# A change to a kernel

A Trainium2 kernel in Tile. Each change is traced through the code before it is run; then its result is given, and at the end why.

## The inputs

From the reference program:

~~~python
D_MODEL = 1024
BATCH = 1
SEQ = 256
DEPTH = 1
N_HEADS = 16
HEAD_DIM = D_MODEL // N_HEADS
ATTN_WIDTH = N_HEADS * HEAD_DIM
CONV_CHANNELS = D_MODEL
CONV_WIDTH = 31
MOBA_BLOCK = 256
MOBA_TOPK = 3
Q_CHUNK = 32
D_FF = 2816
EPS = 1e-6
NEG_INF = -1e30
IN_COLS = 2 * CONV_CHANNELS + 3 * ATTN_WIDTH + 2 * D_MODEL
SPLITS = (
    CONV_CHANNELS,
    2 * CONV_CHANNELS,
    2 * CONV_CHANNELS + ATTN_WIDTH,
    2 * CONV_CHANNELS + 2 * ATTN_WIDTH,
    2 * CONV_CHANNELS + 3 * ATTN_WIDTH,
    2 * CONV_CHANNELS + 3 * ATTN_WIDTH + D_MODEL,
)
kernel_name = 'hybrid_conformer_conv_moba_block'
_drawn_inputs = setup_inputs
def setup_inputs(seed: int = 0) -> dict:
    key = jax.random.key(seed)
    ks = jax.random.split(key, 20)
    L = DEPTH
    f32 = jnp.float32
    def normal(k, shape, fan_in):
        return jax.random.normal(k, shape, f32) * (fan_in ** -0.5)
    def gain(k, n):
        return 1.0 + 0.02 * jax.random.normal(k, (L, n), f32)
    def bias(k, n):
        return 0.02 * jax.random.normal(k, (L, n), f32)
    return {
        'x': jax.random.normal(ks[0], (BATCH, SEQ, D_MODEL), f32),
        'ffn1_norm': gain(ks[1], D_MODEL),
        'ffn1_w_gate': normal(ks[2], (L, D_MODEL, D_FF), D_MODEL),
        'ffn1_w_up': normal(ks[3], (L, D_MODEL, D_FF), D_MODEL),
        'ffn1_w_down': normal(ks[4], (L, D_FF, D_MODEL), D_FF),
        'mix_norm': gain(ks[5], D_MODEL),
        'w_in': normal(ks[6], (L, D_MODEL, IN_COLS), D_MODEL),
        'conv_dw': normal(ks[7], (L, CONV_WIDTH, CONV_CHANNELS), CONV_WIDTH),
        'conv_dw_bias': bias(ks[8], CONV_CHANNELS),
        'conv_ln_gain': gain(ks[9], CONV_CHANNELS),
        'conv_ln_bias': bias(ks[10], CONV_CHANNELS),
        'w_conv_proj': normal(ks[11], (L, CONV_CHANNELS, D_MODEL), CONV_CHANNELS),
        'q_norm': gain(ks[12], HEAD_DIM),
        'k_norm': gain(ks[13], HEAD_DIM),
        'w_attn_proj': normal(ks[14], (L, ATTN_WIDTH, D_MODEL), ATTN_WIDTH),
        'w_out': normal(ks[15], (L, D_MODEL, D_MODEL), D_MODEL),
        'ffn2_norm': gain(ks[16], D_MODEL),
        'ffn2_w_gate': normal(ks[17], (L, D_MODEL, D_FF), D_MODEL),
        'ffn2_w_up': normal(ks[18], (L, D_MODEL, D_FF), D_MODEL),
        'ffn2_w_down': normal(ks[19], (L, D_FF, D_MODEL), D_FF),
    }
def setup_inputs(seed=0):
    import zlib
    import numpy as np
    out = dict(_drawn_inputs(seed))
    spreads = {}
    factors = {'ffn1_norm': 6.046,
     'mix_norm': 6.681,
     'conv_dw_bias': 34.64,
     'conv_ln_gain': 170.547,
     'conv_ln_bias': 174.702,
     'q_norm': 24.936,
     'k_norm': 22.616,
     'ffn2_norm': 28.535}
    for name, (base, spread) in spreads.items():
        noise = np.random.default_rng([zlib.crc32(name.encode()), seed]).standard_normal(out[name].shape)
        drawn = base * np.exp(spread * noise) if base else spread * noise
        out[name] = jnp.asarray(drawn.astype(out[name].dtype))
    for name, factor in factors.items():
        out[name] = (out[name] * factor).astype(out[name].dtype)
    return out
~~~

## The kernel

This version passes the check below.

~~~python
from contextlib import nullcontext
import numpy as np
import concourse.bacc as bacc
import concourse.bass as bass
import concourse.tile as tile
from concourse import mybir
from concourse.bass_utils import run_bass_kernel_spmd
from concourse.masks import make_causal_mask, make_identity
F32 = mybir.dt.float32
F32R = mybir.dt.float32r
AF = mybir.ActivationFunctionType
ALU = mybir.AluOpType
AX = mybir.AxisListType
P = 128
S = 256
D = 1024
KD = D // P
FF = 2816
KF = FF // P
H = 16
HD = 64
TAPS = 31
EPS = 1e-6
NEG = -1e30
CH = 512
C_GM, C_G2, C_QN, C_KN = 0, 8, 16, 17
C_CB, C_LG, C_LB, C_DW = 18, 26, 34, 42
C_ALL = C_DW + KD * TAPS
KP = 2
RAW_BUFS, HI_BUFS, LO_BUFS = 5, 5, 5
B8_BUFS = 12
SIDE = 1.0, 1.6
PUMP = 3, 3, 3, 4
POOL_LO = 1.0
WARM = 8
LATER = 2
class Build:
    def __init__(self, nc, tc, io, pools):
        self.nc, self.tc, self.io = nc, tc, io
        self.const, self.wp, self.b8p, self.tmp, self.ps = pools
        self.bg = []
        self.share = 0.0
        self.credit = 0.0
        self.side = 0.0
        self.anchor = None
        self.later = []
    def big(self, name, dt=F32):
        return self.b8p.tile([P, 2048], dt, tag="b8", name=name)
    def acc(self):
        return self.ps.tile([P, CH], F32, tag="acc", name="acc", bufs=3)
    def cv(self):
        return self.ps.tile([P, CH], F32, tag="cv", name="cv", bufs=1)
    def tr(self):
        return self.ps.tile([P, CH], F32, tag="tr", name="tr", bufs=2)
    def tr2(self):
        return self.ps.tile([P, 2 * CH], F32, tag="tr2", name="tr2", bufs=1)
    def pump(self, n=1):
        self.credit += n
        with nullcontext():
            while self.credit >= 1 and self.bg:
                try:
                    next(self.bg[0])
                    self.credit -= 1
                except StopIteration:
                    self.bg.pop(0)
        if not self.bg:
            self.credit = 0
    def drain(self):
        while self.bg:
            self.pump(1000)
    def flush(self):
        todo, self.later = self.later, []
        for f in todo:
            f()
    def split(self, raw, hi, lo, pool_lo):
        nc = self.nc
        nc.scalar.copy(hi, raw)
        eng = nc.gpsimd if pool_lo else nc.vector
        ins = eng.tensor_tensor(lo, raw, hi.bitcast(F32), ALU.subtract)
        if not pool_lo:
            self.anchor = ins
    def gemm_first(self, x0, w0, rest, hT):
        nc = self.nc
        acc = [self.cv(), self.tr()]
        hTh, hTl = hT
        ah, al = self.parts(*hT)
        for k in range(KD):
            raw = self.wp.tile([P, KP * CH], F32, tag="raw", name="raw", bufs=RAW_BUFS)
            hi = self.wp.tile([P, KP * CH], F32R, tag="hi", name="hi", bufs=HI_BUFS)
            lo = self.wp.tile([P, KP * CH], F32R, tag="lo", name="lo", bufs=LO_BUFS)
            if k == 0:
                nc.sync.dma_start(x0, self.io["x0"])
                nc.sync.dma_start(raw[:, :CH], w0)
                xk = x0[:, KD:]
            else:
                self.last_dma = nc.sync.dma_start(raw[:, : CH + S], rest[:, k - 1, :])
                xk = raw[:, CH : CH + S]
            g = x0[:, k : k + 1]
            sl = slice(k * S, (k + 1) * S)
            nc.scalar.activation(hTh[:, sl], xk, AF.Copy, scale=g)
            nc.vector.scalar_tensor_tensor(
                hTl[:, sl], xk, g, hTh[:, sl].bitcast(F32), ALU.mult, ALU.subtract
            )
            self.split(raw[:, :CH], hi[:, :CH], lo[:, :CH], False)
            for t in range(2):
                o, st, sp = acc[t], k == 0, k == KD - 1
                nc.tensor.matmul(o, ah(k, t), hi[:, :CH], start=st, stop=False)
                nc.tensor.matmul(o, ah(k, t), lo[:, :CH], start=False, stop=False)
                nc.tensor.matmul(o, al(k, t), hi[:, :CH], start=False, stop=sp)
        return acc
    def gemm(self, w, c, n, kt, ah, al, pump=0, pool=0.0, split_k=None, side=None):
        nc = self.nc
        acc = [self.acc(), self.acc()]
        k0 = 0
        npiece = 0
        sizes = list(split_k) if split_k else []
        while sum(sizes) < kt:
            sizes.append(min(KP, kt - sum(sizes)))
        for kp in sizes:
            raw = self.wp.tile([P, KP * CH], F32, tag="raw", name="raw", bufs=RAW_BUFS)
            hi = self.wp.tile([P, KP * CH], F32R, tag="hi", name="hi", bufs=HI_BUFS)
            lo = self.wp.tile([P, KP * CH], F32R, tag="lo", name="lo", bufs=LO_BUFS)
            self.last_dma = nc.sync.dma_start(
                raw[:, : kp * n].rearrange("p (k n) -> p k n", n=n), w(c, k0, kp)
            )
            self.share += pool
            pool_lo = self.share >= 1.0
            if pool_lo:
                self.share -= 1.0
            self.split(raw[:, : kp * n], hi[:, : kp * n], lo[:, : kp * n], pool_lo)
            for t in range(2):
                o = acc[t][:, :n]
                for j in range(kp):
                    k = k0 + j
                    wh, wl = hi[:, j * n : (j + 1) * n], lo[:, j * n : (j + 1) * n]
                    st, sp = k == 0, k == kt - 1
                    nc.tensor.matmul(o, ah(k, t), wh, start=st, stop=False)
                    nc.tensor.matmul(o, ah(k, t), wl, start=False, stop=False)
                    nc.tensor.matmul(o, al(k, t), wh, start=False, stop=sp)
            k0 += kp
            npiece += 1
            if npiece == LATER:
                self.flush()
            if side is not None:
                self.side += side[1]
                while self.side >= 1:
                    self.side -= 1
                    next(side[0], None)
            self.pump(pump)
        return acc
    def rsqrt_mean(self, ss, n, width):
        nc = self.nc
        ms = self.tmp.tile([P, width], F32, tag=f"ms{width}", name="ms", bufs=2)
        nc.scalar.activation(ms, ss, AF.Copy, bias=EPS, scale=1.0 / n)
        r = self.tmp.tile([P, width], F32, tag=f"rs{width}", name="rs", bufs=4)
        nc.gpsimd.tensor_tensor(r, ms, self.neghalf[:, :width], ALU.pow)
        return r
    def sum_squares(self, x, ss, t, c):
        junk = self.tmp.tile([P, CH], F32, tag="junk", name="junk", bufs=2)
        self.nc.scalar.activation(
            junk, x[:, t * D + c * CH : t * D + (c + 1) * CH], AF.Square,
            accum_out=ss[:, c * 2 + t : c * 2 + t + 1],
        )
    def rms(self, ss):
        s2 = self.tmp.tile([P, 2], F32, tag="ss2", name="ss2", bufs=2)
        self.nc.vector.tensor_tensor(s2, ss[:, 0:2], ss[:, 2:4], ALU.add)
        return self.rsqrt_mean(s2, D, 2)
    def to_T(self, src, hi, lo, k0, n, gain=None):
        nc = self.nc
        ps = self.tr2() if n > 2 else self.tr()
        for j in range(n):
            for t in range(2):
                nc.tensor.transpose(
                    ps[:, j * S + t * P : j * S + (t + 1) * P], src(t, j), self.ident
                )
        return self.split_T(ps, hi, lo, k0, n, gain)
    def split_T(self, ps, hi, lo, k0, nk, gain):
        nc = self.nc
        if gain is None:
            h = hi[:, k0 * S : (k0 + nk) * S]
            ins = nc.scalar.copy(h, ps[:, : nk * S])
            nc.vector.tensor_tensor(
                lo[:, k0 * S : (k0 + nk) * S], ps[:, : nk * S], h.bitcast(F32), ALU.subtract
            )
            return ins
        for j in range(nk):
            g = self.cst[:, gain + k0 + j : gain + k0 + j + 1]
            h = hi[:, (k0 + j) * S : (k0 + j + 1) * S]
            p = ps[:, j * S : (j + 1) * S]
            nc.scalar.activation(h, p, AF.Copy, scale=g)
            nc.vector.scalar_tensor_tensor(
                lo[:, (k0 + j) * S : (k0 + j + 1) * S], p, g, h.bitcast(F32),
                ALU.mult, ALU.subtract,
            )
    @staticmethod
    def parts(hi, lo):
        def ap(x):
            if isinstance(x, list):
                return lambda k, t: x[k // 8][:, (k % 8) * S + t * P : (k % 8) * S + (t + 1) * P]
            return lambda k, t: x[:, k * S + t * P : k * S + (t + 1) * P]
        return ap(hi), ap(lo)
    def ffn(self, wgu, wd, hT, rstd_of, x, emit, tail=None, first=None):
        nc = self.nc
        ah, al = self.parts(*hT)
        aTh = [self.big(f"aTh{i}", F32R) for i in range(3)]
        aTl = [self.big(f"aTl{i}", F32R) for i in range(3)]
        c = 0
        widths = [CH] * (FF // CH) + ([FF % CH] if FF % CH else [])
        off = 0
        rstd = None
        for i, n in enumerate(widths):
            last = i == len(widths) - 1
            if not last:
                if first is not None and i == 0:
                    g = first()
                else:
                    g = self.gemm(wgu, c, n, KD, ah, al)
                c += 1
                u = None
                if rstd is None:
                    if first is not None:
                        u = self.gemm(wgu, c, n, KD, ah, al)
                    rstd = rstd_of()
                sg = []
                for t in range(2):
                    s = self.tmp.tile([P, CH], F32, tag="sg", name="sg", bufs=3)
                    nc.scalar.activation(
                        s[:, :n], g[t][:, :n], AF.Silu, scale=rstd[:, t : t + 1]
                    )
                    sg.append(s)
                if u is None:
                    u = self.gemm(wgu, c, n, KD, ah, al)
                c += 1
                up = [u[t][:, :n] for t in range(2)]
            else:
                g = self.gemm(wgu, c, 2 * n, KD, ah, al)
                c += 1
                sg = []
                for t in range(2):
                    s = self.tmp.tile([P, CH], F32, tag="sg", name="sg", bufs=3)
                    nc.scalar.activation(
                        s[:, :n], g[t][:, :n], AF.Silu, scale=rstd[:, t : t + 1]
                    )
                    sg.append(s)
                up = [g[t][:, n : 2 * n] for t in range(2)]
            av = []
            for t in range(2):
                a = self.tmp.tile([P, CH], F32, tag="av", name="av", bufs=3)
                nc.vector.scalar_tensor_tensor(
                    a[:, :n], up[t], rstd[:, t : t + 1], sg[t][:, :n], ALU.mult, ALU.mult
                )
                av.append(a)
            def transp(av=av, off=off, n=n):
                k = off // P
                self.to_T(
                    lambda t, q: av[t][:, q * P : (q + 1) * P],
                    aTh[k // 8], aTl[k // 8], k % 8, n // P,
                )
            self.later.append(transp)
            off += n
        dh, dl = self.parts(aTh, aTl)
        for c in range(D // CH):
            acc = self.gemm(wd, c, CH, KF, dh, dl)
            for t in range(2):
                emit(t, c, acc[t])
            if tail:
                tail(c)
    def residual_T(self, x_new, ss, hi, lo, gain):
        def transp(c):
            self.to_T(
                lambda t, q: x_new[:, t * D + c * CH + q * P : t * D + c * CH + (q + 1) * P],
                hi, lo, c * 4, 4, gain,
            )
            for t in range(2):
                self.sum_squares(x_new, ss, t, c)
        def tail(c):
            self.later.append(lambda: transp(c))
        return tail
    def conv(self, uT, i):
        nc = self.nc
        cst = self.cst
        acc = self.cv()
        for j in range(TAPS - 1, -1, -1):
            sh = TAPS - 1 - j
            for q in range(2):
                c = 2 * i + q
                w = cst[:, C_DW + c * TAPS + j : C_DW + c * TAPS + j + 1]
                o = acc[:, q * S + sh : (q + 1) * S]
                u = uT[i][:, q * S : (q + 1) * S - sh]
                if sh == 0:
                    nc.vector.tensor_scalar(
                        o, u, w, cst[:, C_CB + c : C_CB + c + 1], ALU.mult, ALU.add
                    )
                else:
                    nc.vector.scalar_tensor_tensor(o, u, w, o, ALU.mult, ALU.add)
            yield 1
        nc.scalar.copy(uT[i], acc)
    def conv_norm(self, yT, ynat):
        nc = self.nc
        for t in range(2):
            for c0 in range(0, KD, 4):
                ps = self.tr()
                for q in range(4):
                    c = c0 + q
                    nc.tensor.transpose(
                        ps[:, q * P : (q + 1) * P],
                        yT[c // 2][:, (c % 2) * S + t * P : (c % 2) * S + (t + 1) * P],
                        self.ident,
                    )
                nc.scalar.copy(ynat[:, t * D + c0 * P : t * D + (c0 + 4) * P], ps)
                yield 1
            st = self.tmp.tile([P, 2, 6], F32, tag="bst", name="bst", bufs=2)
            for c in range(2):
                nc.vector.bn_stats(st[:, c, :], ynat[:, t * D + c * CH : t * D + (c + 1) * CH])
            mv = self.tmp.tile([P, 2], F32, tag="mv", name="mv", bufs=2)
            nc.vector.bn_aggr(mv, st)
            r = self.rsqrt_mean(mv[:, 1:2], 1, 1)
            yield 1
            for c in range(2):
                y = ynat[:, t * D + c * CH : t * D + (c + 1) * CH]
                nc.vector.tensor_scalar(y, y, mv[:, 0:1], r, ALU.subtract, ALU.mult)
            yield 1
    def conv_act(self, ynat, hi, lo, after):
        nc = self.nc
        cst = self.cst
        for c in range(0, KD, 2):
            ps = self.tr()
            for q in range(2):
                for t in range(2):
                    nc.tensor.transpose(
                        ps[:, q * S + t * P : q * S + (t + 1) * P],
                        ynat[:, t * D + (c + q) * P : t * D + (c + q + 1) * P], self.ident,
                    )
            z = self.tmp.tile([P, CH], F32, tag="junk", name="z", bufs=2)
            with self.tc.issue_after(after.ins):
                for q in range(2):
                    nc.scalar.activation(
                        z[:, q * S : (q + 1) * S], ps[:, q * S : (q + 1) * S], AF.Silu,
                        bias=cst[:, C_LB + c + q : C_LB + c + q + 1],
                        scale=cst[:, C_LG + c + q : C_LG + c + q + 1],
                    )
            h = hi[:, c * S : (c + 2) * S]
            nc.scalar.copy(h, z)
            nc.vector.tensor_tensor(lo[:, c * S : (c + 2) * S], z, h.bitcast(F32), ALU.subtract)
    def head_norm(self, acc, rstd, c, dst, gain, rq=None):
        nc = self.nc
        xs = []
        for t in range(2):
            r1 = rstd[:, t : t + 1]
            x = self.tmp.tile([P, CH], F32, tag="sg", name="hx", bufs=3)
            nc.scalar.activation(x, acc[t], AF.Copy, scale=r1)
            sq = self.tmp.tile([P, CH], F32, tag="junk", name="hsq", bufs=2)
            nc.scalar.activation(sq, acc[t], AF.Square, scale=r1)
            ss = self.tmp.tile([P, 8], F32, tag="hss", name="hss", bufs=2)
            nc.vector.tensor_reduce(
                ss, sq.rearrange("p (h d) -> p h d", d=HD), AX.X, ALU.add
            )
            if rq is not None:
                ms = self.tmp.tile([P, 8], F32, tag="ms8", name="ms", bufs=2)
                nc.scalar.activation(ms, ss, AF.Copy, bias=HD * EPS)
                nc.gpsimd.tensor_tensor(rq[:, :, t], ms, self.neghalf, ALU.pow)
                xs.append(x)
                continue
            r = self.rsqrt_mean(ss, HD, 8)
            xn = self.tmp.tile([P, CH], F32, tag="av", name="hxn", bufs=3)
            nc.vector.tensor_tensor(
                xn.rearrange("p (h d) -> p h d", d=HD),
                x.rearrange("p (h d) -> p h d", d=HD),
                r.unsqueeze(2).to_broadcast((P, 8, HD)), ALU.mult,
            )
            xs.append(xn)
        def transp():
            ps = self.tr2()
            for q in range(4):
                for t in range(2):
                    nc.tensor.transpose(
                        ps[:, q * S + t * P : q * S + (t + 1) * P],
                        xs[t][:, q * P : (q + 1) * P], self.ident,
                    )
            k = c * 4
            nc.scalar.activation(
                dst[:, k * S : (k + 4) * S], ps, AF.Copy, scale=self.cst[:, gain : gain + 1]
            )
        self.later.append(transp)
    def attention(self, qT, kT, v, oh, ol, rq):
        nc = self.nc
        state = {}
        def blk(q, t):
            o = q * 3 * P + t * P
            return slice(o, o + (t + 1) * P)
        def score(b):
            both = self.tr2()
            ps = [both[:, :CH], both[:, CH:]]
            for t in range(2):
                for q in range(2):
                    r = slice(q * HD, (q + 1) * HD)
                    nc.tensor.matmul(
                        ps[q][:, t * P : t * P + (t + 1) * P],
                        qT[r, b * S + t * P : b * S + (t + 1) * P],
                        kT[r, b * S : b * S + (t + 1) * P],
                        start=True, stop=True,
                    )
            pr = self.tmp.tile([P, 6 * P], F32, tag="pr", name="pr", bufs=2)
            mx = both[:, 3 * P : 3 * P + 4]
            nb = self.tmp.tile([P, 4], F32, tag="nb", name="nb", bufs=2)
            sums = self.tmp.tile([P, 4], F32, tag="sums", name="sums", bufs=2)
            for q in range(2):
                for t in range(2):
                    i = q * 2 + t
                    nc.vector.tensor_tensor_reduce(
                        pr[:, blk(q, t)], ps[q][:, t * P : t * P + (t + 1) * P],
                        self.mask[:, (1 - t) * P :], 1.0, NEG,
                        ALU.add, ALU.max, mx[:, i : i + 1],
                    )
            f = rq[b // 4].rearrange("p h t -> p (h t)")[:, (b % 4) * 4 : (b % 4) * 4 + 4]
            self.anchor = nc.vector.scalar_tensor_tensor(
                nb, mx, -1.0, f, ALU.mult, ALU.mult
            )
            for q in range(2):
                for t in range(2):
                    i = q * 2 + t
                    nc.scalar.activation(
                        pr[:, blk(q, t)], pr[:, blk(q, t)], AF.Exp, bias=nb[:, i : i + 1],
                        scale=f[:, i : i + 1], accum_out=sums[:, i : i + 1],
                    )
            rs = self.tmp.tile([P, 4], F32, tag="rsum", name="rsum", bufs=2)
            nc.vector.reciprocal(rs, sums)
            for q in range(2):
                for t in range(2):
                    i = q * 2 + t
                    nc.scalar.activation(
                        pr[:, blk(q, t)], pr[:, blk(q, t)], AF.Copy, scale=rs[:, i : i + 1]
                    )
            state[b] = pr
        def flip(b):
            pr = state[b]
            pT = self.tmp.tile([P, 6 * P], F32, tag="pT", name="pT", bufs=2)
            ps = self.tr2()
            for q in range(2):
                for i in range(3):
                    o = (q * 3 + i) * P
                    nc.tensor.transpose(
                        ps[:, q * CH + i * P : q * CH + (i + 1) * P], pr[:, o : o + P], self.ident
                    )
            nc.scalar.copy(
                pT.rearrange("p (q n) -> p q n", q=2),
                ps.rearrange("p (q n) -> p q n", q=2)[:, :, : 3 * P],
            )
            state[b] = pT
        def value(b):
            pT = state.pop(b)
            ps = self.tr()
            for kt in range(2):
                for q in range(2):
                    h = b * 2 + q
                    o = q * 3 * P + kt * 2 * P
                    n = (2 - kt) * P
                    nc.tensor.matmul(
                        ps[q * HD : (q + 1) * HD, kt * P : S],
                        v[:, kt * D + h * HD : kt * D + (h + 1) * HD],
                        pT[:, o : o + n],
                        start=kt == 0, stop=kt == 1, skip_group_check=True,
                    )
            self.last_att = self.split_T(ps, oh, ol, b, 1, None)
        NB = H // 2
        for b in range(NB + 1):
            if b < NB:
                score(b)
                yield 1
            if b > 0:
                flip(b - 1)
                yield 1
                value(b - 1)
                yield 1
    def run(self):
        nc, tc, io = self.nc, self.tc, self.io
        cst = self.cst = self.const.tile([P, C_ALL], F32, name="cst")
        x = self.big("x")
        hTh, hTl = self.big("hTh", F32R), self.big("hTl", F32R)
        def w_of(name, kt, first=0):
            t = io[name]
            def f(c, k0, kp):
                base = (c - first) * P * kt * CH
                a = t[base : base + P * kt * CH].rearrange("(p k n) -> p k n", p=P, n=CH)
                return a[:, k0 : k0 + kp, :]
            return f
        warm = self.const.tile([P, 1], F32, name="warm")
        nc.vector.memset(warm, 0.0)
        nc.scalar.activation(warm, warm, AF.Silu)
        idle = self.const.tile([P, P], F32, name="idle")
        nc.vector.memset(idle, 0.0)
        wps = self.tr()
        for _ in range(WARM):
            nc.tensor.matmul(wps[:, :P], idle, idle, start=True, stop=True)
        x0 = self.const.tile([P, KD + S], F32, name="x0")
        self.neghalf = self.const.tile([P, 8], F32, name="neghalf")
        nc.gpsimd.memset(self.neghalf, -0.5)
        self.ident = self.const.tile([P, P], F32, name="ident")
        make_identity(nc, self.ident)
        self.mask = self.const.tile([P, 2 * P], F32, name="mask")
        nc.gpsimd.memset(self.mask, 0.0)
        make_causal_mask(nc, self.mask[:, P:], mask_val=NEG)
        def ss_tile(name):
            return self.tmp.tile([P, 4], F32, tag="ss", name=name, bufs=2)
        def first():
            return self.gemm_first(
                x0, io["w1f"][: P * CH].rearrange("(p n) -> p n", n=CH),
                io["w1f"][P * CH :].rearrange("(p k n) -> p k n", p=P, n=CH + S), (hTh, hTl),
            )
        ss0 = ss_tile("ss0")
        def rstd_x():
            with tc.issue_after(self.last_dma.ins):
                nc.sync.dma_start(
                    x.rearrange("p (t d) -> p t d", t=2),
                    io["x"].rearrange("(t p) d -> p t d", p=P),
                )
                nc.sync.dma_start(cst, io["cst"])
            for t in range(2):
                for c in range(2):
                    self.sum_squares(x, ss0, t, c)
            return self.rms(ss0)
        x1 = self.big("x1")
        h1h, h1l = self.big("h1h", F32R), self.big("h1l", F32R)
        ss1 = ss_tile("ss1")
        def emit_into(dst, src):
            def emit(t, c, acc):
                sl = slice(t * D + c * CH, t * D + (c + 1) * CH)
                nc.vector.scalar_tensor_tensor(
                    dst[:, sl], acc, 0.5, src[:, sl], ALU.mult, ALU.add
                )
            return emit
        self.ffn(
            w_of("w1gu", KD, first=1), w_of("w1d", KF), (hTh, hTl), rstd_x, x, emit_into(x1, x),
            self.residual_T(x1, ss1, h1h, h1l, C_GM), first=first,
        )
        w_in = w_of("w_in", KD)
        mh, ml = self.parts(h1h, h1l)
        uT = [self.const.tile([P, 2 * S], F32, name=f"uT{i}") for i in range(KD // 2)]
        rstd = None
        ynat = self.const.tile([P, 2 * D], F32, name="ynat")
        for i in range(KD // 2):
            ba = self.gemm(w_in, i, CH, KD, mh, ml, pump=PUMP[0], pool=POOL_LO if i else 0)
            if rstd is None:
                rstd = self.rms(ss1)
            un = []
            for t in range(2):
                s = self.tmp.tile([P, CH], F32, tag="sg", name="sb", bufs=3)
                nc.scalar.activation(
                    s[:, :S], ba[t][:, :S], AF.Sigmoid, scale=rstd[:, t : t + 1]
                )
                u = self.tmp.tile([P, CH], F32, tag="av", name="un", bufs=3)
                nc.vector.scalar_tensor_tensor(
                    u[:, :S], ba[t][:, S:], rstd[:, t : t + 1], s[:, :S], ALU.mult, ALU.mult
                )
                un.append(u)
            def transp(i=i, un=un):
                ps = self.tr()
                for q in range(2):
                    for t in range(2):
                        nc.tensor.transpose(
                            ps[:, q * S + t * P : q * S + (t + 1) * P],
                            un[t][:, q * P : (q + 1) * P], self.ident,
                        )
                nc.scalar.copy(uT[i], ps)
                self.bg.append(self.conv(uT, i))
            self.later.append(transp)
        qT, kT, v = self.big("qT"), self.big("kT"), self.big("v")
        oh, ol = self.big("oh", F32R), self.big("ol", F32R)
        rq = [self.const.tile([P, 8, 2], F32, name=f"rq{c}") for c in range(2)]
        att = self.attention(qT, kT, v, oh, ol, rq)
        cn = 4
        for c in range(2):
            side = (att, SIDE[0]) if c else None
            for dst, gain in ((kT, C_KN), (qT, C_QN)):
                acc = self.gemm(w_in, cn, CH, KD, mh, ml, pump=PUMP[1], pool=POOL_LO, side=side)
                cn += 1
                self.head_norm(acc, rstd, c, dst, gain, rq[c] if gain == C_QN else None)
            acc = self.gemm(w_in, cn, CH, KD, mh, ml, pump=PUMP[1], pool=POOL_LO, side=side)
            cn += 1
            for t in range(2):
                nc.scalar.activation(
                    v[:, t * D + c * CH : t * D + (c + 1) * CH], acc[t], AF.Copy,
                    scale=rstd[:, t : t + 1],
                )
        gates = []
        for g in range(2):
            dst = self.big(f"gate{g}")
            gates.append(dst)
            for c in range(2):
                if g and c:
                    self.bg.append(self.conv_norm(uT, ynat))
                acc = self.gemm(
                    w_in, cn, CH, KD, mh, ml, pump=PUMP[2], pool=POOL_LO, side=(att, SIDE[1])
                )
                cn += 1
                for t in range(2):
                    nc.scalar.activation(
                        dst[:, t * D + c * CH : t * D + (c + 1) * CH], acc[t], AF.Copy,
                        scale=rstd[:, t : t + 1],
                    )
        for _ in att:
            pass
        u2h, u2l = self.big("u2h", F32R), self.big("u2l", F32R)
        gb, ga = gates
        ph, pl = self.parts(oh, ol)
        wb = w_of("w_attn", KD)
        with tc.issue_after(self.last_att.ins):
            for g in (gb, ga):
                for i in range(4):
                    sl = slice(i * CH, (i + 1) * CH)
                    last = nc.scalar.activation(g[:, sl], g[:, sl], AF.Sigmoid)
        for c in range(2):
            acc = self.gemm(wb, c, CH, KD, ph, pl, pump=PUMP[3], pool=POOL_LO)
            if c:
                self.drain()
                self.conv_act(ynat, u2h, u2l, last)
            for t in range(2):
                sl = slice(t * D + c * CH, t * D + (c + 1) * CH)
                nc.vector.tensor_tensor(gb[:, sl], acc[t], gb[:, sl], ALU.mult)
        mTh, mTl = self.big("mTh", F32R), self.big("mTl", F32R)
        ph, pl = self.parts(u2h, u2l)
        wa = w_of("w_conv", KD)
        for c in range(2):
            acc = self.gemm(wa, c, CH, KD, ph, pl)
            for t in range(2):
                sl = slice(t * D + c * CH, t * D + (c + 1) * CH)
                nc.vector.tensor_tensor(ga[:, sl], acc[t], ga[:, sl], ALU.mult)
                nc.vector.tensor_tensor(gb[:, sl], ga[:, sl], gb[:, sl], ALU.add)
            def transp(c=c):
                self.to_T(
                    lambda t, q: gb[:, t * D + c * CH + q * P : t * D + c * CH + (q + 1) * P],
                    mTh, mTl, c * 4, 4,
                )
            self.later.append(transp)
        x2 = self.big("x2")
        h2h, h2l = self.big("h2h", F32R), self.big("h2l", F32R)
        ss2 = ss_tile("ss2t")
        tail = self.residual_T(x2, ss2, h2h, h2l, C_G2)
        ph, pl = self.parts(mTh, mTl)
        wo = w_of("w_out", KD)
        for c in range(2):
            acc = self.gemm(wo, c, CH, KD, ph, pl)
            for t in range(2):
                sl = slice(t * D + c * CH, t * D + (c + 1) * CH)
                nc.vector.tensor_tensor(x2[:, sl], acc[t], x1[:, sl], ALU.add)
            tail(c)
        out = io["out"]
        def emit_out(t, c, acc):
            sl = slice(t * D + c * CH, t * D + (c + 1) * CH)
            o = self.tmp.tile([P, CH], F32, tag="sg", name="ot", bufs=3)
            for i in range(2):
                h = slice(i * S, (i + 1) * S)
                xs = x2[:, t * D + c * CH + i * S : t * D + c * CH + (i + 1) * S]
                nc.vector.scalar_tensor_tensor(o[:, h], acc[:, h], 0.5, xs, ALU.mult, ALU.add)
                nc.sync.dma_start(
                    out[t * P : (t + 1) * P, c * CH + i * S : c * CH + (i + 1) * S], o[:, h]
                )
        self.ffn(
            w_of("w2gu", KD), w_of("w2d", KF), (h2h, h2l), lambda: self.rms(ss2), x2, emit_out
        )
def _pack(cols, kt):
    return np.concatenate(
        [c.reshape(kt, P, c.shape[1]).transpose(1, 0, 2).reshape(-1) for c in cols]
    )
def _chunks(w):
    return [w[:, i : i + CH] for i in range(0, w.shape[1], CH)]
def _gate_up(g, u):
    cols = []
    for i in range(0, FF - FF % CH, CH):
        cols += [g[:, i : i + CH], u[:, i : i + CH]]
    r = FF - FF % CH
    cols.append(np.concatenate([g[:, r:], u[:, r:]], axis=1))
    return _pack(cols, KD)
def kernel(x, ffn1_norm, ffn1_w_gate, ffn1_w_up, ffn1_w_down, mix_norm, w_in,
           conv_dw, conv_dw_bias, conv_ln_gain, conv_ln_bias, w_conv_proj,
           q_norm, k_norm, w_attn_proj, w_out,
           ffn2_norm, ffn2_w_gate, ffn2_w_up, ffn2_w_down):
    x2d = np.asarray(x).reshape(S, D)
    def feat(v):
        return np.asarray(v).reshape(KD, P).T
    def head(v):
        return np.concatenate([np.asarray(v).reshape(HD)] * 2)[:, None]
    dw = np.asarray(conv_dw)[0].reshape(TAPS, KD, P).transpose(2, 1, 0).reshape(P, KD * TAPS)
    cst = np.ascontiguousarray(np.concatenate(
        [feat(mix_norm), feat(ffn2_norm), head(q_norm), head(k_norm),
         feat(conv_dw_bias), feat(conv_ln_gain), feat(conv_ln_bias), dw], axis=1))
    xT = np.ascontiguousarray(x2d.T.reshape(KD, P, S).transpose(1, 0, 2))
    gu1 = _gate_up(np.asarray(ffn1_w_gate)[0], np.asarray(ffn1_w_up)[0])
    w1 = gu1[: P * KD * CH].reshape(P, KD, CH)
    first = np.concatenate([w1[:, 1:], xT[:, 1:]], axis=2)
    wi = np.asarray(w_in)[0]
    sec = [wi[:, i * D : (i + 1) * D] for i in range(7)]
    ca, cb, q, k, v, ga, gb = [_chunks(s) for s in sec]
    ba = [
        np.concatenate([c[i // 2][:, h : h + S] for c in (cb, ca)], axis=1)
        for i in range(4) for h in [(i % 2) * S]
    ]
    order = [*ba, k[0], q[0], v[0], k[1], q[1], v[1], *gb, *ga]
    data = {
        "x": np.ascontiguousarray(x2d),
        "x0": np.ascontiguousarray(np.concatenate([feat(ffn1_norm), xT[:, 0]], axis=1)),
        "w1f": np.concatenate([w1[:, 0].reshape(-1), first.reshape(-1)]),
        "cst": cst,
        "w1gu": gu1[P * KD * CH :],
        "w1d": _pack(_chunks(np.asarray(ffn1_w_down)[0]), KF),
        "w_in": _pack(order, KD),
        "w_conv": _pack(_chunks(np.asarray(w_conv_proj)[0]), KD),
        "w_attn": _pack(_chunks(np.asarray(w_attn_proj)[0]), KD),
        "w_out": _pack(_chunks(np.asarray(w_out)[0]), KD),
        "w2gu": _gate_up(np.asarray(ffn2_w_gate)[0], np.asarray(ffn2_w_up)[0]),
        "w2d": _pack(_chunks(np.asarray(ffn2_w_down)[0]), KF),
    }
    nc = bacc.Bacc("TRN2", target_bir_lowering=False, num_devices=1)
    io = {n: nc.dram_tensor(n, a.shape, F32, kind="ExternalInput").ap() for n, a in data.items()}
    io["out"] = nc.dram_tensor("out", (S, D), F32, kind="ExternalOutput").ap()
    with tile.TileContext(nc, schedule_with_timeline_sim=True) as tc:
        with (
            tc.tile_pool(name="const", bufs=1) as const,
            tc.tile_pool(name="wp", bufs=1) as wp,
            tc.tile_pool(name="b8p", bufs=B8_BUFS) as b8p,
            tc.tile_pool(name="tmp", bufs=2) as tmp,
            tc.tile_pool(name="ps", bufs=1, space=bass.MemoryType.PSUM) as ps,
        ):
            Build(nc, tc, io, (const, wp, b8p, tmp, ps)).run()
    res = run_bass_kernel_spmd(nc, [data], core_ids=[0])
    return res.results[0]["out"].reshape(1, S, D)
~~~

## The check

Each version is built for the chip and then run in the instruction-level simulator with its race detector on. The run must end, and the outputs must be finite and agree with the reference within bounds. A version can fail by a data race, a semaphore race, a deadlock, NaN or inf, wrong values, a read of memory that it has not written, or a refusal by the build. The simulator fills memory that was never written with NaN and refuses most reads of bytes that still belong to an earlier tile. Tile gives a tile its slot at its first write; tiles of one tag take their slots in the order in which the code first writes them, while other ready work may be reordered; a deadlock over slots is found when the kernel is built. The race detector takes semaphore waits and drains, with what follows from them, as order. Queue order serves between TensorE's matmuls and transposes, except in the row-tile case below; on another engine it does not order a compute instruction's write after an earlier compute instruction's read, whatever the distance. It also counts as data races, when nothing orders them, two engines on one PSUM bank and 32-partition quadrant, reads included; two matmuls from different row tiles of one tiling mode into one bank and quadrant; and two Pool instructions in which different Q7 cores both read or both write the same 16 partitions, the cores being counted from each operand's start partition. A wait on an engine's compute instruction covers its earlier compute instructions. Most reads of SBUF or PSUM bytes last written under another tensor's name are refused, padding included.

## Change 1, to the kernel above

~~~diff
--- before.py
+++ after.py
@@ -29,8 +29,13 @@
 KP = 2
 RAW_BUFS, HI_BUFS, LO_BUFS = 5, 5, 5
 B8_BUFS = 12
-SIDE = 1.0, 1.6
-PUMP = 3, 3, 3, 4
+W_IN = [
+    ("u", 0), ("u", 1), ("k", 0), ("q", 0), ("v", 0), ("u", 2), ("k", 1), ("q", 1), ("v", 1),
+    ("u", 3), ("b", 0), ("b", 1), ("a", 0), ("a", 1),
+]
+SIDE = [0] * 5 + [0.75] * 4 + [0.95] * 5
+NORM_AT = "a", 0
+PUMP = 3.5, 4
 POOL_LO = 1.0
 WARM = 8
 LATER = 2
@@ -49,11 +54,9 @@
     def acc(self):
         return self.ps.tile([P, CH], F32, tag="acc", name="acc", bufs=3)
     def cv(self):
-        return self.ps.tile([P, CH], F32, tag="cv", name="cv", bufs=1)
+        return self.ps.tile([P, CH], F32, tag="cv", name="cv", bufs=2)
     def tr(self):
-        return self.ps.tile([P, CH], F32, tag="tr", name="tr", bufs=2)
-    def tr2(self):
-        return self.ps.tile([P, 2 * CH], F32, tag="tr2", name="tr2", bufs=1)
+        return self.ps.tile([P, CH], F32, tag="tr", name="tr", bufs=3)
     def pump(self, n=1):
         self.credit += n
         with nullcontext():
@@ -81,7 +84,7 @@
             self.anchor = ins
     def gemm_first(self, x0, w0, rest, hT):
         nc = self.nc
-        acc = [self.cv(), self.tr()]
+        acc = [self.cv(), self.cv()]
         hTh, hTl = hT
         ah, al = self.parts(*hT)
         for k in range(KD):
@@ -167,13 +170,14 @@
         return self.rsqrt_mean(s2, D, 2)
     def to_T(self, src, hi, lo, k0, n, gain=None):
         nc = self.nc
-        ps = self.tr2() if n > 2 else self.tr()
-        for j in range(n):
-            for t in range(2):
-                nc.tensor.transpose(
-                    ps[:, j * S + t * P : j * S + (t + 1) * P], src(t, j), self.ident
-                )
-        return self.split_T(ps, hi, lo, k0, n, gain)
+        for j in range(0, n, 2):
+            ps = self.tr()
+            for q in range(2):
+                for t in range(2):
+                    nc.tensor.transpose(
+                        ps[:, q * S + t * P : q * S + (t + 1) * P], src(t, j + q), self.ident
+                    )
+            self.split_T(ps, hi, lo, k0 + j, 2, gain)
     def split_T(self, ps, hi, lo, k0, nk, gain):
         nc = self.nc
         if gain is None:
@@ -279,22 +283,23 @@
     def conv(self, uT, i):
         nc = self.nc
         cst = self.cst
-        acc = self.cv()
+        acc = [self.cv()[:, :S], self.cv()[:, :S]]
         for j in range(TAPS - 1, -1, -1):
             sh = TAPS - 1 - j
             for q in range(2):
                 c = 2 * i + q
                 w = cst[:, C_DW + c * TAPS + j : C_DW + c * TAPS + j + 1]
-                o = acc[:, q * S + sh : (q + 1) * S]
+                o = acc[q][:, sh:]
                 u = uT[i][:, q * S : (q + 1) * S - sh]
                 if sh == 0:
-                    nc.vector.tensor_scalar(
-                        o, u, w, cst[:, C_CB + c : C_CB + c + 1], ALU.mult, ALU.add
+                    nc.scalar.activation(
+                        o, u, AF.Identity, bias=cst[:, C_CB + c : C_CB + c + 1], scale=w
                     )
                 else:
                     nc.vector.scalar_tensor_tensor(o, u, w, o, ALU.mult, ALU.add)
             yield 1
-        nc.scalar.copy(uT[i], acc)
+        for q in range(2):
+            nc.scalar.copy(uT[i][:, q * S : (q + 1) * S], acc[q])
     def conv_norm(self, yT, ynat):
         nc = self.nc
         for t in range(2):
@@ -370,17 +375,18 @@
             )
             xs.append(xn)
         def transp():
-            ps = self.tr2()
-            for q in range(4):
-                for t in range(2):
-                    nc.tensor.transpose(
-                        ps[:, q * S + t * P : q * S + (t + 1) * P],
-                        xs[t][:, q * P : (q + 1) * P], self.ident,
-                    )
-            k = c * 4
-            nc.scalar.activation(
-                dst[:, k * S : (k + 4) * S], ps, AF.Copy, scale=self.cst[:, gain : gain + 1]
-            )
+            for j in range(0, 4, 2):
+                ps = self.tr()
+                for q in range(2):
+                    for t in range(2):
+                        nc.tensor.transpose(
+                            ps[:, q * S + t * P : q * S + (t + 1) * P],
+                            xs[t][:, (j + q) * P : (j + q + 1) * P], self.ident,
+                        )
+                k = c * 4 + j
+                nc.scalar.activation(
+                    dst[:, k * S : (k + 2) * S], ps, AF.Copy, scale=self.cst[:, gain : gain + 1]
+                )
         self.later.append(transp)
     def attention(self, qT, kT, v, oh, ol, rq):
         nc = self.nc
@@ -389,8 +395,7 @@
             o = q * 3 * P + t * P
             return slice(o, o + (t + 1) * P)
         def score(b):
-            both = self.tr2()
-            ps = [both[:, :CH], both[:, CH:]]
+            ps = [self.tr(), self.tr()]
             for t in range(2):
                 for q in range(2):
                     r = slice(q * HD, (q + 1) * HD)
@@ -401,11 +406,11 @@
                         start=True, stop=True,
                     )
             pr = self.tmp.tile([P, 6 * P], F32, tag="pr", name="pr", bufs=2)
-            mx = both[:, 3 * P : 3 * P + 4]
+            mx = ps[0][:, 3 * P : 3 * P + 4]
             nb = self.tmp.tile([P, 4], F32, tag="nb", name="nb", bufs=2)
             sums = self.tmp.tile([P, 4], F32, tag="sums", name="sums", bufs=2)
-            for q in range(2):
-                for t in range(2):
+            for t in range(2):
+                for q in range(2):
                     i = q * 2 + t
                     nc.vector.tensor_tensor_reduce(
                         pr[:, blk(q, t)], ps[q][:, t * P : t * P + (t + 1) * P],
@@ -435,17 +440,14 @@
         def flip(b):
             pr = state[b]
             pT = self.tmp.tile([P, 6 * P], F32, tag="pT", name="pT", bufs=2)
-            ps = self.tr2()
             for q in range(2):
+                ps = self.tr()
                 for i in range(3):
                     o = (q * 3 + i) * P
                     nc.tensor.transpose(
-                        ps[:, q * CH + i * P : q * CH + (i + 1) * P], pr[:, o : o + P], self.ident
-                    )
-            nc.scalar.copy(
-                pT.rearrange("p (q n) -> p q n", q=2),
-                ps.rearrange("p (q n) -> p q n", q=2)[:, :, : 3 * P],
-            )
+                        ps[:, i * P : (i + 1) * P], pr[:, o : o + P], self.ident
+                    )
+                nc.scalar.copy(pT[:, q * 3 * P : (q + 1) * 3 * P], ps[:, : 3 * P])
             state[b] = pT
         def value(b):
             pT = state.pop(b)
@@ -538,10 +540,12 @@
         uT = [self.const.tile([P, 2 * S], F32, name=f"uT{i}") for i in range(KD // 2)]
         rstd = None
         ynat = self.const.tile([P, 2 * D], F32, name="ynat")
-        for i in range(KD // 2):
-            ba = self.gemm(w_in, i, CH, KD, mh, ml, pump=PUMP[0], pool=POOL_LO if i else 0)
-            if rstd is None:
-                rstd = self.rms(ss1)
+        qT, kT, v = self.big("qT"), self.big("kT"), self.big("v")
+        oh, ol = self.big("oh", F32R), self.big("ol", F32R)
+        rq = [self.const.tile([P, 8, 2], F32, name=f"rq{c}") for c in range(2)]
+        att = self.attention(qT, kT, v, oh, ol, rq)
+        gates = []
+        def conv_in(i, ba):
             un = []
             for t in range(2):
                 s = self.tmp.tile([P, CH], F32, tag="sg", name="sb", bufs=3)
@@ -553,7 +557,7 @@
                     u[:, :S], ba[t][:, S:], rstd[:, t : t + 1], s[:, :S], ALU.mult, ALU.mult
                 )
                 un.append(u)
-            def transp(i=i, un=un):
+            def transp():
                 ps = self.tr()
                 for q in range(2):
                     for t in range(2):
@@ -564,40 +568,33 @@
                 nc.scalar.copy(uT[i], ps)
                 self.bg.append(self.conv(uT, i))
             self.later.append(transp)
-        qT, kT, v = self.big("qT"), self.big("kT"), self.big("v")
-        oh, ol = self.big("oh", F32R), self.big("ol", F32R)
-        rq = [self.const.tile([P, 8, 2], F32, name=f"rq{c}") for c in range(2)]
-        att = self.attention(qT, kT, v, oh, ol, rq)
-        cn = 4
-        for c in range(2):
-            side = (att, SIDE[0]) if c else None
-            for dst, gain in ((kT, C_KN), (qT, C_QN)):
-                acc = self.gemm(w_in, cn, CH, KD, mh, ml, pump=PUMP[1], pool=POOL_LO, side=side)
-                cn += 1
-                self.head_norm(acc, rstd, c, dst, gain, rq[c] if gain == C_QN else None)
-            acc = self.gemm(w_in, cn, CH, KD, mh, ml, pump=PUMP[1], pool=POOL_LO, side=side)
-            cn += 1
+        def scaled(dst, c, acc):
             for t in range(2):
                 nc.scalar.activation(
-                    v[:, t * D + c * CH : t * D + (c + 1) * CH], acc[t], AF.Copy,
+                    dst[:, t * D + c * CH : t * D + (c + 1) * CH], acc[t], AF.Copy,
                     scale=rstd[:, t : t + 1],
                 )
-        gates = []
-        for g in range(2):
-            dst = self.big(f"gate{g}")
-            gates.append(dst)
-            for c in range(2):
-                if g and c:
-                    self.bg.append(self.conv_norm(uT, ynat))
-                acc = self.gemm(
-                    w_in, cn, CH, KD, mh, ml, pump=PUMP[2], pool=POOL_LO, side=(att, SIDE[1])
-                )
-                cn += 1
-                for t in range(2):
-                    nc.scalar.activation(
-                        dst[:, t * D + c * CH : t * D + (c + 1) * CH], acc[t], AF.Copy,
-                        scale=rstd[:, t : t + 1],
-                    )
+        for cn, (what, c) in enumerate(W_IN):
+            if (what, c) == NORM_AT:
+                self.bg.append(self.conv_norm(uT, ynat))
+            acc = self.gemm(
+                w_in, cn, CH, KD, mh, ml, pump=PUMP[0], pool=POOL_LO if cn else 0,
+                side=(att, SIDE[cn]),
+            )
+            if rstd is None:
+                rstd = self.rms(ss1)
+            if what == "u":
+                conv_in(c, acc)
+            elif what == "k":
+                self.head_norm(acc, rstd, c, kT, C_KN)
+            elif what == "q":
+                self.head_norm(acc, rstd, c, qT, C_QN, rq[c])
+            elif what == "v":
+                scaled(v, c, acc)
+            else:
+                if c == 0:
+                    gates.append(self.big(f"gate_{what}"))
+                scaled(gates[-1], c, acc)
         for _ in att:
             pass
         u2h, u2l = self.big("u2h", F32R), self.big("u2l", F32R)
@@ -610,7 +607,7 @@
                     sl = slice(i * CH, (i + 1) * CH)
                     last = nc.scalar.activation(g[:, sl], g[:, sl], AF.Sigmoid)
         for c in range(2):
-            acc = self.gemm(wb, c, CH, KD, ph, pl, pump=PUMP[3], pool=POOL_LO)
+            acc = self.gemm(wb, c, CH, KD, ph, pl, pump=PUMP[1], pool=POOL_LO)
             if c:
                 self.drain()
                 self.conv_act(ynat, u2h, u2l, last)
@@ -695,7 +692,8 @@
         np.concatenate([c[i // 2][:, h : h + S] for c in (cb, ca)], axis=1)
         for i in range(4) for h in [(i % 2) * S]
     ]
-    order = [*ba, k[0], q[0], v[0], k[1], q[1], v[1], *gb, *ga]
+    sections = {"u": ba, "k": k, "q": q, "v": v, "a": ga, "b": gb}
+    order = [sections[what][c] for what, c in W_IN]
     data = {
         "x": np.ascontiguousarray(x2d),
         "x0": np.ascontiguousarray(np.concatenate([feat(ffn1_norm), xT[:, 0]], axis=1)),
~~~

### Trace

1. Hunks in order.
- Constants: `W_IN` (14 chunks), `SIDE` per chunk, `NORM_AT = "a", 0`, `PUMP = 3.5, 4`.
- PSUM tags: `cv` 1 to 2 bufs, `tr` 2 to 3, `tr2` removed.
- `gemm_first`: both accumulators from `cv`.
- `to_T`: one `tr` tile per pair of k blocks.
- `conv`: two `cv` tiles, first tap on ScalarE, two copies back to `uT[i]`.
- `head_norm.transp`, `score`, `flip`: `tr2` replaced by `tr` tiles; t and q loops swapped in `score`.
- `run`: one loop over `W_IN`; `qT`, `kT`, `v`, `oh`, `ol` declared earlier; `conv_norm` appended at cn=12.
- Host: `order` built from `W_IN`.

2. PSUM banks: acc 3 + cv 2 + tr 3 = 8, equal to the 8 banks. Before: 3+1+2+2 = 8. It fits.

3. `gemm_first` holds both `cv` slots until the Silu reads in `ffn`; no other `cv` tile is written before `conv`. `to_T` is called with n = 4 or n = 256//128 = 2, both even, and `split_T(..., k0 + j, 2, gain)` indexes `gain + k0 + j` correctly.

4. `conv`: at sh=0, `AF.Identity` with AP bias and scale writes `acc[q][:, 0:256]` in fp32 from ScalarE, which may write PSUM. Later taps read `o` as their single PSUM input, width 256 − sh on both sides. Generators run one at a time through `bg[0]`, so two `cv` slots suffice. The copies back cover all of `uT[i]`.

5. `score`: the two row tiles (q=0 on partitions 0-63, q=1 on 64-127) write separate tiles, hence separate banks. `mx` sits at columns 384-387 of `ps[0]`, beyond the scores at 0-383, and is written before `nb` reads it. `score` holds 2 of 3 `tr` slots, and all its readers are issued before the yield. `flip` and `value` take one each, released in the same step. No slot cycle arises.

6. Attention pacing. Each `gemm` has 4 pieces (KD=8, KP=2); `flush` runs at piece 2, before the side step. Step order: 1 = score0, then score(b) at 3b−1, flip(b−1) at 3b, value(b−1) at 3b+1; 24 steps in all.
- cn 0-4: side 0. `kT` chunk 0 is flushed in cn3, `qT` chunk 0 in cn4, `v` chunk 0 after cn4.
- cn 5-8: 3 steps each, 12 in total (0.75 is exact). Step 11 would be score(4) by 3·4−1 = 11.
- score(4) reads `qT[r, 4*S ...]`, chunk 1, and `rq[1]`. `q1` is cn7; its transposes flush at cn8 piece 2.
- In cn8 the side sum starts at 0: piece 1 gives 0.75, no step; piece 2 gives 1.5, step 10 = value(2), after the flush; piece 3 gives step 11 = score(4); piece 4 gives step 12 = flip(3).
- So score(4) follows the flush of `qT` chunk 1; `kT` chunk 1 was flushed in cn7 and `rq[1]` written after cn7.
- value(3) is step 13 and needs heads 6-7, `v` chunk 0. value(4) is step 16, in cn9 or later, after `scaled(v, 1, acc)` at the end of cn8. The reads are covered.

7. Conv pacing: does `conv_norm` get queued behind all four convs? `pump` adds 3.5 per piece and zeroes the credit when `bg` is empty. Each conv yields 31 times; the final `next` costs no credit.
- conv0 is appended at cn1 piece 2, conv1 at cn2 piece 2, conv2 at cn6 piece 2 (u2 is cn5), conv3 at cn10 piece 2 (u3 is cn9).
- All four appends precede the `conv_norm` append before cn12. `bg` is first in, first out, so `conv_norm` starts only after conv3 has issued its copies into `uT[3]`.
- Count: cn1 gives 10.5, each later gemm 14. conv0 and conv1 need 62: 10.5 + 14·4 = 66.5 by the end of cn5, so `bg` empties. conv2 gets 10.5 + 14 + 14 by cn8 and ends. conv3 gets 10.5 in cn10, 14 in cn11 and ends in cn12; `conv_norm` (8 yields) then runs. `drain` before `conv_act` remains.

8. Deferred transposes against `sg` and `av` slots (3 bufs each). `flush` at piece 2 of the next gemm issues each `transp` before the next post-gemm writes of those tags.
- u1 then k0: `un` (av ×2) is read at the cn2 flush, then `hxn` (av ×2) is written after cn2.
- q0: `xs` holds `hx` (sg ×2), read at the cn4 flush; the next sg writes come after cn5.
- q1 likewise at the cn8 flush, next sg after cn9. Every release is issued before the slot is needed.

9. `b8` slots (12), by first write. At the start of the mix phase x1, h1h, h1l are live; the FFN1 tiles are released once the down gemm and `emit` finish. Added: kT, qT, v, oh, ol (8), gate_b at cn10, gate_a at cn12 (10). After attention, qT, kT and v are released and h1h, h1l end with cn13; u2h and u2l follow. The peak is 10, below 12. Only the order of first writes matters, and kT, qT, v keep it.

10. `rstd` from `self.rms(ss1)` after cn0: `ss1` chunk 1 is written by the `residual_T` tail flushed at cn0 piece 2. The closures `conv_in` and `scaled` read `rstd` after assignment. The same flush writes h1h k=4..7 before pieces 3 and 4 read them. The tag `rs2` (4 bufs) is written only by `rms`; `conv_norm` uses `rs1`/`ms1`, the k norm `rs8`. `ms8` is shared with bufs=2 at both sites, short-lived.

11. FFN down gemm: the last `transp` (off=2560, k=20, 21) is flushed at piece 2 of the first down gemm, before pieces 11 reads it; `aTh[2]` at k%8 = 4 is written by the new paired loop. Earlier chunks give k=0,4,…,16 with n=4, all within tile bounds.

12. Host order: `"b"` maps to `gb`, `"a"` to `ga`; `gates` is appended b first, matching `gb, ga = gates`. Chunk index `cn` matches `_pack(order, KD)`, every chunk 512 wide.

13. Engine pairs on a PSUM bank: ScalarE writes `acc[q]` and VectorE then reads the same bytes, a tracked dependency; the closing ScalarE copy depends on the last tap. In `split_T` both engines touch one tile, and the VectorE subtract also depends on `h`, written by the ScalarE op; same-bank pairs of two engines within one tile are serialized by Tile.

14. No fault was found. The riskiest new access is score(4) reading `qT` chunk 1 in cn8 piece 3; it is closed by `if npiece == LATER: self.flush()` at piece 2 together with `[0.75] * 4`. The forecast is a pass.

Verdict before the run: it passes the check (chance of passing: 88 in 100).

### Result

The version passed the check.

## Why change 1 passed

A near version failed with a data race:

~~~text
PsumBankConflict: PSUM bank conflict (core 0): PE WRITE(tr_2197) and the earlier PE WRITE(tr_2197) both use PSUM bank 2, partitions 0-31, and nothing orders them: the earlier instruction is PE instruction #1149 and engine PE is only synchronized with PE instructions through #1118. PSUM collision: two Tensor Engine matmuls from different row tiles (stationary operands at SBUF partitions 0 and 64, tiling mode 64x128) write the same PSUM bank quadrant (partitions 0-127 and 0-127) without ordering. The PE array runs different row tiles of one tiling mode concurrently; on trn2 this is NRT error 1004 (PSUM_COLLISION) at 4 or more fp32 columns per matmul and silently wrong sums at 1-2 columns.
[cut]
~~~

From that version to this one:

~~~diff
--- before.py
+++ after.py
@@ -396,11 +396,10 @@
             return slice(o, o + (t + 1) * P)
         def score(b):
-            ps = []
-            for t in range(2):
-                ps.append(self.tr())
+            ps = [self.tr(), self.tr()]
+            for t in range(2):
                 for q in range(2):
                     r = slice(q * HD, (q + 1) * HD)
                     nc.tensor.matmul(
-                        ps[t][:, q * (t + 1) * P : (q + 1) * (t + 1) * P],
+                        ps[q][:, t * P : t * P + (t + 1) * P],
                         qT[r, b * S + t * P : b * S + (t + 1) * P],
                         kT[r, b * S : b * S + (t + 1) * P],
@@ -408,5 +407,5 @@
                     )
             pr = self.tmp.tile([P, 6 * P], F32, tag="pr", name="pr", bufs=2)
-            mx = ps[0][:, 2 * P : 2 * P + 4]
+            mx = ps[0][:, 3 * P : 3 * P + 4]
             nb = self.tmp.tile([P, 4], F32, tag="nb", name="nb", bufs=2)
             sums = self.tmp.tile([P, 4], F32, tag="sums", name="sums", bufs=2)
@@ -415,5 +414,5 @@
                     i = q * 2 + t
                     nc.vector.tensor_tensor_reduce(
-                        pr[:, blk(q, t)], ps[t][:, q * (t + 1) * P : (q + 1) * (t + 1) * P],
+                        pr[:, blk(q, t)], ps[q][:, t * P : t * P + (t + 1) * P],
                         self.mask[:, (1 - t) * P :], 1.0, NEG,
                         ALU.add, ALU.max, mx[:, i : i + 1],
~~~

The most fragile place is `score`, where removing `tr2` forced a new PSUM layout. Its matmuls slice `r = slice(q * HD, (q + 1) * HD)`, so q=0 has its operands at SBUF partition 0 and q=1 at partition 64: two row tiles. The check states that queue order does not serve across row tiles, and the Trainium skill, "PSUM — Partial Sum Buffer", states that two TensorE writes from different row tiles of one tiling mode into one bank and quadrant collide.

`ps = [self.tr(), self.tr()]` with the output `ps[q][:, t * P : t * P + (t + 1) * P]` gives each row tile its own tile and bank. The two matmuls sharing `ps[q]` (t=0 at columns 0-127, t=1 at 128-383) come from one row tile. In the earlier kernel `both[:, :CH]` and `both[:, CH:]` gave the same separation.

The near version indexed by t: `ps[t][:, q * (t + 1) * P : (q + 1) * (t + 1) * P]` sends q=0 and q=1 into one tile, at disjoint columns. The message reports two PE writes to `tr_2197`, bank 2, stationary operands at partitions 0 and 64, tiling mode 64x128; only `score` has stationary operands at partition 64, so these are its q=0 and q=1 matmuls into one `ps[t]`. Message and skill page agree. The pass is a simulator result; a chip run is not run.

The trace in hindsight. Step 5 decided it: one `tr` tile per row tile. Step 14 named score(4) as riskiest; the near version failed on the bank split instead.

False details, none decisive:
- Step 6, "24 steps in all": 1 + 7·3 + 2 = 24 yields holds, but the step-order formula fails for b=8, where flip(7) is 23 and value(7) 24.
- Step 5, "`flip` and `value` take one each": `flip` takes two `tr` tiles, one per q, since `ps = self.tr()` stands inside its q loop; each is copied out to `pT` within its own pass of that loop.
- Step 9, "The peak is 10": `mTh`, `mTl`, `x2`, `h2h`, `h2l` and the FFN tiles were not counted, so the figure covers the mix loop alone. There it is one too many in code order: at the paces of step 6, attention's step 24 falls in cn12 piece 1, so `kT`, `qT` and `v` are last read before `gate_a` is first written.

Step 13 rested on Tile's unprinted serialization; the pass settles it, and the slot counts, for the simulator.

To carry over. When a change re-splits PSUM tiles for matmuls of one tiling mode whose operands start at different SBUF partitions (here 0 and 64), check that the tile index follows the row tile, so that no bank and quadrant receives writes from both with nothing ordering them; disjoint columns do not separate them.
